# A change to a kernel

A Trainium2 kernel in Tile. Each change is traced through the code before it is run; then its result is given, and at the end why.

## The inputs

From the reference program:

~~~python
D_MODEL = 1024
BATCH = 1
SEQ = 1024
DEPTH = 1
SSM_HEADS = 16
SSM_HEAD_DIM = 64
SSM_WIDTH = SSM_HEADS * SSM_HEAD_DIM
SSM_GROUPS = 2
SSM_STATE = 128
CONV_WIDTH = 4
CHUNK = 128
CONV_DIM = SSM_WIDTH + 2 * SSM_GROUPS * SSM_STATE
ATT_HEADS = 16
ATT_HEAD_DIM = 64
ATT_WIDTH = ATT_HEADS * ATT_HEAD_DIM
Q_BLOCK = 128
MIX_WIDTH = SSM_WIDTH + ATT_WIDTH
D_FF = 4 * D_MODEL
SPLITS = [SSM_WIDTH,
          SSM_WIDTH + CONV_DIM,
          SSM_WIDTH + CONV_DIM + SSM_HEADS,
          SSM_WIDTH + CONV_DIM + SSM_HEADS + ATT_WIDTH,
          SSM_WIDTH + CONV_DIM + SSM_HEADS + 2 * ATT_WIDTH,
          SSM_WIDTH + CONV_DIM + SSM_HEADS + 3 * ATT_WIDTH]
IN_COLS = SPLITS[-1] + ATT_HEADS
DEEPNORM_ALPHA = (2.0 * DEPTH) ** 0.25
DEEPNORM_BETA = (8.0 * DEPTH) ** -0.25
LN_EPS = 1e-5
RMS_EPS = 1e-5
kernel_name = "hymba_ssd_fox_deepnorm_adaln"
_drawn_inputs = setup_inputs
def setup_inputs(seed: int = 0) -> dict:
    key = jax.random.key(seed)
    ks = jax.random.split(key, 24)
    f32 = jnp.float32
    nrm = lambda k, shape, s: jax.random.normal(k, shape, f32) * s
    dt0 = jnp.exp(jax.random.uniform(ks[6], (DEPTH, SSM_HEADS), f32,
                                     np.log(1e-3).astype(np.float32), np.log(1e-1).astype(np.float32)))
    return {
        "x": nrm(ks[0], (BATCH, SEQ, D_MODEL), 1.0),
        "c": nrm(ks[1], (BATCH, D_MODEL), 1.0),
        "w_ada": nrm(ks[2], (DEPTH, D_MODEL, 6 * D_MODEL), 0.5 * D_MODEL ** -0.5),
        "b_ada": nrm(ks[3], (DEPTH, 6 * D_MODEL), 0.01),
        "w_in": nrm(ks[4], (DEPTH, D_MODEL, IN_COLS), D_MODEL ** -0.5),
        "conv_w": nrm(ks[5], (DEPTH, CONV_WIDTH, CONV_DIM), CONV_WIDTH ** -0.5),
        "conv_b": nrm(ks[7], (DEPTH, CONV_DIM), 0.01),
        "dt_bias": dt0 + jnp.log(-jnp.expm1(-dt0)),
        "a_log": jnp.log(jax.random.uniform(ks[8], (DEPTH, SSM_HEADS), f32, 1.0, 16.0)),
        "d_skip": 1.0 + nrm(ks[9], (DEPTH, SSM_HEADS), 0.1),
        "ssm_norm_w": 1.0 + nrm(ks[10], (DEPTH, SSM_WIDTH), 0.05),
        "f_bias": jax.random.uniform(ks[11], (DEPTH, ATT_HEADS), f32, 1.0, 4.0),
        "attn_norm_w": 1.0 + nrm(ks[12], (DEPTH, ATT_WIDTH), 0.05),
        "w_out": nrm(ks[13], (DEPTH, MIX_WIDTH, D_MODEL), DEEPNORM_BETA * MIX_WIDTH ** -0.5),
        "ln1_g": 1.0 + nrm(ks[14], (DEPTH, D_MODEL), 0.05),
        "ln1_b": nrm(ks[15], (DEPTH, D_MODEL), 0.01),
        "w_ff_in": nrm(ks[16], (DEPTH, D_MODEL, D_FF), D_MODEL ** -0.5),
        "w_ff_out": nrm(ks[17], (DEPTH, D_FF, D_MODEL), DEEPNORM_BETA * D_FF ** -0.5),
        "ln2_g": 1.0 + nrm(ks[18], (DEPTH, D_MODEL), 0.05),
        "ln2_b": nrm(ks[19], (DEPTH, D_MODEL), 0.01),
    }
def setup_inputs(seed=0):
    import zlib
    import numpy as np
    out = dict(_drawn_inputs(seed))
    spreads = {}
    factors = {'b_ada': 3.593,
     'conv_b': 8.0,
     'ssm_norm_w': 3.402,
     'attn_norm_w': 3.369,
     'ln1_b': 5.587,
     'ln2_b': 5.694}
    for name, (base, spread) in spreads.items():
        noise = np.random.default_rng([zlib.crc32(name.encode()), seed]).standard_normal(out[name].shape)
        drawn = base * np.exp(spread * noise) if base else spread * noise
        out[name] = __import__('jax').numpy.asarray(drawn.astype(out[name].dtype))
    for name, factor in factors.items():
        out[name] = (out[name] * factor).astype(out[name].dtype)
    return out
~~~

## The kernel

This version passes the check below.

~~~python
from contextlib import ExitStack, contextmanager
import concourse.bass as bass
import concourse.tile as tile
from concourse import mybir
from concourse.masks import make_identity
from concourse._compat import with_exitstack
F32 = mybir.dt.float32
F32R = mybir.dt.float32r
BF16 = mybir.dt.bfloat16
AF = mybir.ActivationFunctionType
ALU = mybir.AluOpType
PSUM = bass.MemoryType.PSUM
DRAM = bass.MemoryType.DRAM
P = 128
D = 1024
T = 1024
KT = D // P
TB = T // P
NH = 16
NPAIR = 8
NF = 32
ALPHA = 2.0 ** 0.25
LN_EPS = 1e-5
RMS_EPS = 1e-5
NEG = -1.0e30
TAPS = None
@with_exitstack
def layer_kernel(ctx, tc, x, xT, c, w_ada, b_ada_t, b_ada, w_in, w_dtf, conv_w, conv_b, dtf_bias,
                 a_log, d_skip, norm_w, w_out, ln1_t, ln_rows, w1, w2, out):
    nc = tc.nc
    def tap(name, t):
        if TAPS is not None and name in TAPS:
            shape = list(t.shape)
            o = nc.dram_tensor(f"tap_{name}", shape, F32, kind="ExternalOutput").ap()
            nc.sync.dma_start(out=o, in_=t)
    cst = ctx.enter_context(tc.tile_pool(name="cst", bufs=1))
    sb = ctx.enter_context(tc.tile_pool(name="sb", bufs=1))
    sm = ctx.enter_context(tc.tile_pool(name="sm", bufs=4))
    ps = ctx.enter_context(tc.tile_pool(name="ps", bufs=1, space=PSUM))
    dr = ctx.enter_context(tc.tile_pool(name="dr", bufs=1, space=DRAM))
    SLOTS = {"hx": 8, "qk": 8, "v": 4, "w": 3, "raw": 2, "P": 5, "pt": 4, "cum": 2, "misc": 3}
    def T4(tag, name, dt=F32, shape=(P, 1024)):
        return sb.tile(list(shape), dt, name=name, tag=tag, bufs=SLOTS[tag])
    def R4(tag, name, shape=(P, 1024)):
        return T4(tag, name, F32R, shape)
    PB = {"mm": 1, "S": 2, "t": 2, "o": 1}
    def PT(tag, name, shape=(P, 512), dt=F32):
        return ps.tile(list(shape), dt, name=name, tag=tag, bufs=PB[tag])
    def mm(o, l, r, start, stop):
        nc.tensor.matmul(o, l, r, start=start, stop=stop)
    def load(o, i):
        return nc.sync.dma_start(out=o, in_=i)
    store = load
    @contextmanager
    def after(ins):
        with tc.issue_after(ins.ins):
            yield
    def split(raw, hi, lo, hi_eng="pool", scale=None, lo_eng="dve"):
        if scale is None:
            if hi_eng == "pool":
                nc.gpsimd.tensor_scalar(hi, raw, 1.0, 1.0, op0=ALU.mult, op1=ALU.mult)
            elif hi_eng == "act":
                nc.scalar.copy(hi, raw)
            else:
                nc.vector.tensor_copy(hi, raw)
            eng = nc.vector if lo_eng == "dve" else nc.gpsimd
            eng.tensor_tensor(lo, raw, hi.bitcast(F32), op=ALU.subtract)
        else:
            nc.scalar.activation(hi, raw, AF.Copy, scale=scale)
            nc.vector.scalar_tensor_tensor(lo, raw, scale, hi.bitcast(F32), op0=ALU.mult, op1=ALU.subtract)
    identf = cst.tile([P, P], F32, name="identf")
    make_identity(nc, identf)
    identb = cst.tile([P, P], BF16, name="identb")
    nc.vector.tensor_copy(identb, identf)
    ones = cst.tile([P, P], F32, name="ones")
    nc.vector.memset(ones, 1.0)
    tri = cst.tile([P, P], F32, name="tri")
    nc.gpsimd.affine_select(tri, ones, pattern=[[1, P]], compare_op=ALU.is_ge, fill=0.0, base=0,
                            channel_multiplier=-1)
    maskf = cst.tile([P, P], F32, name="maskf")
    nc.vector.memset(maskf, 0.0)
    nc.gpsimd.affine_select(maskf, maskf, pattern=[[-1, P]], compare_op=ALU.is_ge, fill=NEG, base=0,
                            channel_multiplier=1)
    maskb = cst.tile([P, P], BF16, name="maskb")
    nc.vector.tensor_copy(maskb, maskf)
    mhalf = cst.tile([P, 8], F32, name="mhalf")
    nc.vector.memset(mhalf, -0.5)
    sgn = cst.tile([P, 32], F32, name="sgn")
    nc.vector.memset(sgn[:, :16], 1.0)
    nc.vector.memset(sgn[:, 16:], -1.0)
    c_sb = cst.tile([P, KT], F32, name="c_sb")
    load(c_sb, c)
    c_act = cst.tile([P, KT], F32, name="c_act")
    nc.scalar.activation(c_act, c_sb, AF.Silu)
    b_t = cst.tile([P, 48], F32, name="b_t")
    load(b_t, b_ada_t)
    cw = cst.tile([P, 12, 4], F32, name="cw")
    load(cw, conv_w)
    cb_ = cst.tile([P, 12], F32, name="cb_")
    load(cb_, conv_b)
    dsk = cst.tile([P, 8], F32, name="dsk")
    load(dsk, d_skip)
    nw = cst.tile([P, 16], F32, name="nw")
    load(nw, norm_w)
    l1t = cst.tile([P, 16], F32, name="l1t")
    load(l1t, ln1_t)
    dtfb = cst.tile([P, 32], F32, name="dtfb")
    load(dtfb, dtf_bias.partition_broadcast(P))
    alog = cst.tile([P, 16], F32, name="alog")
    load(alog, a_log.partition_broadcast(P))
    SH1, SC1, G1, SH2, SC2, G2 = range(6)
    mod_t = cst.tile([P, 6, KT], F32, name="mod_t")
    def ada_sum(sec, j, tag, name):
        raw = T4(tag, "raw_ada", shape=(P, KT, P))
        load(raw, w_ada[sec * 8 + j])
        nc.gpsimd.tensor_tensor(raw, raw, c_act.unsqueeze(2).broadcast_to([P, KT, P]), op=ALU.mult)
        red = sb.tile([P, P], F32, name="ada_red", tag="q2", bufs=4)
        nc.vector.tensor_reduce(red, raw.rearrange("p k c -> p c k"), axis=mybir.AxisListType.X, op=ALU.add)
        return red
    hT = []
    def h_tile(j):
        pst = PT(("t", "o")[j % 2], "ada_ps", (P, 2))
        if j < 4:
            raw = T4("pt", "raw_ada", shape=(P, KT, P))
            load(raw, w_ada[SC1 * 8 + j])
            for k in range(KT):
                mm(pst[:, 0:1], raw[:, k, :], c_act[:, k:k + 1], k == 0, k == KT - 1)
        else:
            mm(pst[:, 0:1], ada_sum(SC1, j, ("P", "pt")[j % 2], "r"), ones[:, 0:1], True, True)
        mm(pst[:, 1:2], ada_sum(SH1, j, ("P", "pt")[j % 2], "r"), ones[:, 0:1], True, True)
        nc.vector.scalar_tensor_tensor(mod_t[:, SC1, j:j + 1], pst[:, 0:1], 1.0, b_t[:, 8 + j:9 + j],
                                       op0=ALU.add, op1=ALU.add)
        nc.vector.tensor_tensor(mod_t[:, SH1, j:j + 1], pst[:, 1:2], b_t[:, j:j + 1], op=ALU.add)
        xt = T4("v", "xt")
        load(xt, xT[j * P:(j + 1) * P, :])
        nc.scalar.activation(xt, xt, AF.Identity, scale=mod_t[:, SC1, j:j + 1], bias=mod_t[:, SH1, j:j + 1])
        t = sb.tile([P, 2, T], F32R, name="h_hl", tag="hx", bufs=SLOTS["hx"])
        split(xt, t[:, 0, :], t[:, 1, :], "act")
        hT.append((t[:, 0, :], t[:, 1, :]))
    g_rows = {}
    gsum = {}
    def ada_rest(sec, j):
        red = ada_sum(sec, j, "raw", "r")
        pst = PT("mm", "adar_ps", (P, P))
        if sec in (G1, G2):
            mm(pst, ones, red, True, True)
            if j == 0:
                gsum[sec] = dr.tile([P, 1024], F32, name=f"grow{sec}")
            g = sb.tile([P, P], F32, name="ada_g", tag="q2", bufs=4)
            nc.vector.tensor_copy(g, pst)
            load(gsum[sec][:, j * P:(j + 1) * P], g)
        else:
            mm(pst[:, 0:1], red, ones[:, 0:1], True, True)
            nc.vector.tensor_tensor(mod_t[:, sec, j:j + 1], pst[:, 0:1], b_t[:, sec * 8 + j:sec * 8 + j + 1], op=ALU.add)
    rest = [(s, j) for s in (SC2, SH2, G2, G1) for j in range(8)]
    def ada_some(n):
        for _ in range(min(n, len(rest))):
            ada_rest(*rest.pop(0))
    def w_prep(src, hi_eng="pool", tag="w"):
        raw = T4("raw", "raw_w", shape=(P, KT, P))
        ld = load(raw, src)
        w = []
        for kh in range(2):
            t = R4(tag, "w_hl", (P, 2, 4, P))
            split(raw[:, kh * 4:kh * 4 + 4, :], t[:, 0], t[:, 1], hi_eng)
            w.append(t)
        return w, ld
    def wk_(w, k):
        return w[k // 4][:, 0, k % 4, :], w[k // 4][:, 1, k % 4, :]
    def proj(w, half, M=P, o=None, tag="mm", ks=range(KT)):
        if o is None:
            o = PT(tag, "mm_ps")
        ts = slice(half * 512, half * 512 + 512)
        for k in ks:
            whi, wlo = wk_(w, k)
            mm(o[:M], whi, hT[k][0][:, ts], k == 0, False)
            mm(o[:M], whi, hT[k][1][:, ts], False, False)
            mm(o[:M], wlo, hT[k][0][:, ts], False, k == KT - 1)
        return o
    h_tile(0)
    dtf_w = T4("misc", "dtf_w", shape=(P, KT, 32))
    load(dtf_w, w_dtf)
    dtf_t = R4("misc", "dtf_hl", (P, 2, KT, 32))
    split(dtf_w, dtf_t[:, 0], dtf_t[:, 1], "dve")
    ZI, XI, QI, KI, VI = 0, 8, 20, 28, 36
    w_first = [w_prep(w_in[XI + 8], "dve")[0]]
    for j in range(1, KT):
        h_tile(j)
    dtf_raw = T4("misc", "dtf_raw")
    for half in range(2):
        o = proj([dtf_t[:, :, 0:4, :], dtf_t[:, :, 4:8, :]], half, 32, tag=("mm", "o")[half])
        nc.vector.tensor_copy(dtf_raw[:32, half * 512:half * 512 + 512], o[:32])
    tp = PT("t", "t_ps", (P, 8, 32))
    for b in range(TB):
        nc.tensor.transpose(tp[:, b, :], dtf_raw[:32, b * P:(b + 1) * P], identf[:32, :32])
    dtn = cst.tile([P, 8, 32], F32, name="dtn")
    nc.vector.tensor_tensor(dtn, tp, dtfb.unsqueeze(1).broadcast_to([P, 8, 32]), op=ALU.add)
    nc.vector.tensor_tensor(dtn, dtn, sgn.unsqueeze(1).broadcast_to([P, 8, 32]), op=ALU.mult)
    wk = T4("misc", "wk", shape=(P, 4, 256))
    u, s_, s2, q_ = (wk[:, i, :] for i in range(4))
    av = dtn.rearrange("p a b -> p (a b)")
    nc.vector.scalar_tensor_tensor(u, av, -1.0, av, op0=ALU.mult, op1=ALU.min)
    nc.scalar.activation(u, u, AF.Exp)
    nc.vector.tensor_scalar(s_, u, 2.0, None, op0=ALU.add)
    nc.vector.reciprocal(s_, s_)
    nc.vector.tensor_tensor(s_, s_, u, op=ALU.mult)
    nc.vector.tensor_tensor(s2, s_, s_, op=ALU.mult)
    nc.vector.tensor_scalar(q_, s2, 1.0 / 15.0, None, op0=ALU.mult)
    for n in (13, 11, 9, 7, 5, 3):
        nc.vector.scalar_tensor_tensor(q_, q_, 1.0 / n, s2, op0=ALU.add, op1=ALU.mult)
    nc.vector.scalar_tensor_tensor(q_, q_, 1.0, s_, op0=ALU.add, op1=ALU.mult)
    nc.vector.tensor_scalar(u, av, 0.0, None, op0=ALU.max)
    nc.vector.scalar_tensor_tensor(av, q_, 2.0, u, op0=ALU.mult, op1=ALU.add)
    an = cst.tile([P, 16], F32, name="an")
    nc.scalar.activation(an, alog, AF.Exp)
    al = cst.tile([P, 8, 32], F32, name="al")
    nc.vector.tensor_scalar(an, an, -1.0, None, op0=ALU.mult)
    nc.vector.tensor_tensor(al[:, :, :16], dtn[:, :, :16], an.unsqueeze(1).broadcast_to([P, 8, 16]), op=ALU.mult)
    nc.vector.tensor_copy(al[:, :, 16:], dtn[:, :, 16:])
    csp = PT("t", "cs_ps", (P, 8, 32))
    mm(csp.rearrange("p a b -> p (a b)"), tri, al.rearrange("p a b -> p (a b)"), True, True)
    ttp = PT("o", "tt_ps", (P, 8, 32))
    mm(ttp.rearrange("p a b -> p (a b)"), ones, al.rearrange("p a b -> p (a b)"), True, True)
    cs = cst.tile([P, 8, 32], F32, name="cs")
    tot = cst.tile([P, 8, 32], F32, name="tot")
    nc.vector.tensor_copy(tot, ttp)
    nc.vector.tensor_copy(cs, csp)
    off = cst.tile([P, 8, 16], F32, name="off")
    nc.vector.tensor_copy(off[:, 0, :], tot[:, 0, 16:])
    for b in range(1, 7):
        nc.vector.tensor_tensor(off[:, b, :], off[:, b - 1, :], tot[:, b, 16:], op=ALU.add)
    nc.vector.tensor_tensor(cs[:, 1:, 16:], cs[:, 1:, 16:], off[:, 0:7, :], op=ALU.add)
    dte = cst.tile([P, 8, 16], F32, name="dte")
    nc.vector.tensor_tensor(dte, tot[:, :, :16], cs[:, :, :16], op=ALU.subtract)
    nc.scalar.activation(dte, dte, AF.Exp)
    etot = cst.tile([P, 8, 16], F32, name="etot")
    nc.scalar.activation(etot, tot[:, :, :16], AF.Exp)
    rows = T4("misc", "rows")
    for hb in range(2):
        rp = PT("t", "r_ps")
        for b in range(4):
            nc.tensor.transpose(rp[:32, b * P:(b + 1) * P], cs[:, hb * 4 + b, :], identf)
        nc.vector.tensor_copy(rows[:32, hb * 512:hb * 512 + 512], rp[:32])
    rowd = dr.tile([32, T], F32, name="rowd")
    load(rowd, rows[:32])
    def conv_tile(i, utag, atag, w=None, pst=None):
        if w is None:
            w, _ = w_prep(w_in[XI + i])
        u = T4(utag, "conv_u")
        a = T4(atag, "conv_a")
        for half in range(2):
            hs = slice(half * 512, half * 512 + 512)
            o = proj(w, half, o=None if pst is None else pst[:, hs], tag=("mm", "o")[half])
            nc.scalar.copy(u[:, hs], o)
            nc.scalar.activation(a[:, hs], o, AF.Identity, bias=cb_[:, i:i + 1], scale=cw[:, i, 3:4])
        for tapi in (2, 1, 0):
            s = 3 - tapi
            nc.vector.scalar_tensor_tensor(a[:, s:], u[:, :T - s], cw[:, i, tapi:tapi + 1], a[:, s:],
                                           op0=ALU.mult, op1=ALU.add)
        nc.scalar.activation(a, a, AF.Silu)
        return a
    def z_tile(i):
        w, _ = w_prep(w_in[ZI + i])
        z = T4("qk", "z_s")
        for half in range(2):
            o = proj(w, half, tag=("mm", "o")[half])
            nc.scalar.activation(z[:, half * 512:half * 512 + 512], o, AF.Silu)
        return z
    persist = ["P", "P", "P", "P", "P", "pt"]
    CT, BN, CBM = [], [], []
    def group_prep(g):
        wb = w_first[0] if g == 0 else None
        bT = conv_tile(8 + g, "qk", "qk", wb, PT("S", "b_ps", (P, 1024)) if g == 0 else None)
        cT = conv_tile(10 + g, "qk", persist[3 * g], None, PT("S", "c_ps", (P, 1024)) if g == 0 else None)
        bn = T4(persist[3 * g + 1], "b_nat", shape=(P, 8, P))
        cbm = T4(persist[3 * g + 2], "cbm", shape=(P, 8, P))
        btp = PT("S", "s2_ps", (P, 8, P))
        for b in range(8):
            nc.tensor.transpose(btp[:, b, :], bT[:, b * P:(b + 1) * P], identf)
        nc.scalar.copy(bn, btp)
        cbp = PT("S", "s2_ps", (P, 8, P))
        for b in range(8):
            mm(cbp[:, b, :], bT[:, b * P:(b + 1) * P], cT[:, b * P:(b + 1) * P], True, True)
        nc.vector.tensor_tensor(cbm, cbp, tri.unsqueeze(1).broadcast_to([P, 8, P]), op=ALU.mult)
        CT.append(cT)
        BN.append(bn)
        CBM.append(cbm)
    yd = dr.tile([16, P, T], F32, name="yd")
    def ssd(p, xs, z):
        g = p // 4
        h0 = 2 * p
        xp = PT("S", "s2_ps", (P, 8, P))
        for b in range(8):
            nc.tensor.transpose(xp[:, b, :], xs[:, b * P:(b + 1) * P], identf)
        xc = T4("qk", "xc", shape=(P, 8, 2, 64))
        xd = T4("qk", "xd", shape=(P, 8, 2, 64))
        nc.vector.tensor_tensor(xc, xp.rearrange("p c (h d) -> p c h d", h=2),
                                dtn[:, :, h0:h0 + 2].unsqueeze(3).broadcast_to([P, 8, 2, 64]), op=ALU.mult)
        nc.gpsimd.tensor_tensor(xd, xc, dte[:, :, h0:h0 + 2].unsqueeze(3).broadcast_to([P, 8, 2, 64]), op=ALU.mult)
        stp = PT("S", "s2_ps", (P, 8, P))
        for b in range(7):
            mm(stp[:, b, :], BN[g][:, b, :], xd[:, b, :, :].rearrange("p h d -> p (h d)"), True, True)
        pv = T4("pt", "prev", shape=(P, 8, P))
        nc.vector.memset(pv[:, 0, :], 0.0)
        for b in range(7):
            for h in range(2):
                hs = slice(h * 64, h * 64 + 64)
                nc.vector.scalar_tensor_tensor(pv[:, b + 1, hs], pv[:, b, hs], etot[:, b, h0 + h:h0 + h + 1],
                                               stp[:, b, hs], op0=ALU.mult, op1=ALU.add)
        ea = T4("misc", "ea")
        for h in range(2):
            load(ea[h * 64:h * 64 + 64, :], rowd[h0 + h:h0 + h + 1, :].broadcast_to([64, T]))
        nc.scalar.activation(ea, ea, AF.Exp)
        yo = PT("S", "s2_ps", (P, 8, P))
        for b in range(8):
            mm(yo[:, b, :], pv[:, b, :], CT[g][:, b * P:(b + 1) * P], True, True)
        nc.vector.tensor_tensor(ea, yo.rearrange("p c d -> p (c d)"), ea, op=ALU.mult)
        ydg = PT("S", "s2_ps", (P, 8, P))
        for h in range(2):
            ar = T4("cum", "arow", shape=(P, 8, P))
            load(ar.rearrange("p c l -> p (c l)"), rowd[h0 + h:h0 + h + 1, :].broadcast_to([P, T]))
            sc = T4("v", "scores", shape=(P, 8, P))
            nc.gpsimd.tensor_tensor(sc, ar, cs[:, :, h0 + h:h0 + h + 1].broadcast_to([P, 8, P]), op=ALU.subtract)
            nc.vector.tensor_scalar(sc, sc, 0.0, None, op0=ALU.min)
            nc.scalar.activation(sc, sc, AF.Exp)
            nc.vector.tensor_tensor(sc, sc, CBM[g], op=ALU.mult)
            for b in range(8):
                mm(ydg[h * 64:h * 64 + 64, b, :], xc[:, b, h, :], sc[:, b, :], True, True)
        nc.vector.tensor_tensor(ea, ydg.rearrange("p c d -> p (c d)"), ea, op=ALU.add)
        nc.vector.scalar_tensor_tensor(ea, xs, dsk[:, p:p + 1], ea, op0=ALU.mult, op1=ALU.add)
        if p == 0:
            tap("ssdy0", ea)
        nc.vector.tensor_tensor(ea, ea, z, op=ALU.mult)
        store(yd[p], ea)
    group_prep(0)
    xz = [(conv_tile(0, "qk", "qk"), z_tile(0))]
    for p in range(NPAIR):
        wn = w_prep(w_in[XI + p + 1])[0] if p + 1 < NPAIR else None
        ssd(p, *xz[p])
        if p + 1 < NPAIR:
            xz.append((conv_tile(p + 1, "qk", "qk", wn), z_tile(p + 1)))
        if p == 1:
            group_prep(1)
        ada_some(2)
    marks = {}
    def qkv(p, st):
        ws = [w_prep(w_in[QI + p])]
        for n, idx, scale in (("q", KI + p, 0.125), ("k", VI + p, 1.0), ("v", None, None)):
            w, _ = ws[-1]
            if idx is not None:
                ws.append(w_prep(w_in[idx]))
                marks["w"] = ws[-1][1]
                st[n] = ts = [R4("qk", f"{n}_st") for _ in range(2)]
            else:
                vT = T4("misc", "vT")
                st["v"] = []
            for half in range(2):
                hs = slice(half * 512, half * 512 + 512)
                o = PT("mm" if p or half else "o", "mm_ps")
                proj(w, half, o=o, ks=range(0, 4))
                yield
                proj(w, half, o=o, ks=range(4, 8))
                if idx is not None:
                    e = sm.tile([P, 512], F32, name="qk_e", tag="o_half", bufs=2)
                    nc.scalar.activation(e, o, AF.Copy, scale=scale)
                    for h in range(2):
                        mine = slice(h * 64, h * 64 + 64)
                        other = slice(64 - h * 64, 128 - h * 64)
                        t = ts[h]
                        nc.gpsimd.tensor_scalar(t[mine, hs], e[mine, :], 1.0, 1.0, op0=ALU.mult, op1=ALU.mult)
                        nc.vector.tensor_tensor(t[other, hs], e[mine, :], t[mine, hs].bitcast(F32), op=ALU.subtract)
                else:
                    nc.scalar.copy(vT[:, hs], o)
                yield
        for half in range(2):
            vt = R4("v", "v_s", (P, 4, 2, P))
            o = PT("t", "t_ps", (P, 4, 2, 64))
            for b in range(4):
                nc.tensor.transpose(o[:, b, :, :].rearrange("p h d -> p (h d)"),
                                    vT[:, (half * 4 + b) * P:(half * 4 + b + 1) * P], identf)
            nc.scalar.copy(vt[:, :, :, 0:64], o)
            nc.vector.tensor_tensor(vt[:, :, :, 64:128], o, vt[:, :, :, 0:64].bitcast(F32), op=ALU.subtract)
            st["v"].append(vt)
            yield
    def probs(st, h, g, cum):
        q1, k = st["q"][h], st["k"][h]
        t0 = 2 * g * P
        q2 = sb.tile([P, 256], F32R, name="q2", tag="q2", bufs=4)
        store(q2[0:64, :].bitcast(F32), q1[64:128, t0:t0 + 256].bitcast(F32))
        store(q2[64:128, :].bitcast(F32), q1[0:64, t0:t0 + 256].bitcast(F32))
        out = []
        for i in range(2):
            tb = 2 * g + i
            W = (tb + 1) * P
            if g >= 2:
                sp = PT("S", "s_ps", (P, 1024))
                pt = T4("P", "probs")[:, :W]
            elif i == 0:
                sp2 = PT("S", "s_ps", (P, 1024))
                pt2 = T4("P", "probs")
                sp, pt = sp2, pt2[:, :W]
            else:
                sp, pt = sp2[:, 512:], pt2[:, W - P:2 * W - P]
            for s0 in range(0, W, 512):
                s1 = min(W, s0 + 512)
                last = s1 == W
                mm(sp[:, s0:s1], q1[:, tb * P:(tb + 1) * P], k[:, s0:s1], True, False)
                mm(sp[:, s0:s1], q2[:, i * P:(i + 1) * P], k[:, s0:s1], False, not last)
                if last:
                    mm(sp[:, tb * P:W], identb, maskb, False, True)
            m = sm.tile([P, 4], F32, name="m", tag="m", bufs=8)
            nc.vector.tensor_tensor_reduce(out=pt, in0=sp[:, :W], in1=cum[:, :W], op0=ALU.add,
                                           op1=ALU.max, scale=1.0, scalar=-3.0e38, accum_out=m[:, 0:1])
            nc.vector.tensor_scalar(m[:, 1:2], m[:, 0:1], -1.0, None, op0=ALU.mult)
            nc.scalar.activation(pt, pt, AF.Exp, bias=m[:, 1:2], scale=1.0, accum_out=m[:, 2:3])
            nc.vector.reciprocal(m[:, 3:4], m[:, 2:3])
            nc.gpsimd.tensor_scalar(pt, pt, m[:, 3:4], 1.0, op0=ALU.mult, op1=ALU.mult)
            out.append(pt)
        return out
    def weigh(st, h, g, pts, og):
        for cc in range(g + 1):
            last = cc == g
            n = 384 if last else 512
            tp = PT("t", "t_ps")
            blocks = [(0, 0, 0), (0, 1, 128)] + ([(1, 1, 256)] if last else [(1, 0, 256), (1, 1, 384)])
            for sbi, ti, at in blocks:
                s = 2 * cc + sbi
                nc.tensor.transpose(tp[:, at:at + P], pts[ti][:, s * P:(s + 1) * P], identf)
            hl = R4("pt", "pt_hl", (P, 2, 512))
            nc.scalar.copy(hl[:, 0, :n], tp[:, :n])
            nc.vector.tensor_tensor(hl[:, 1, :n], tp[:, :n], hl[:, 0, :n].bitcast(F32), op=ALU.subtract)
            for sbi in range(2):
                s = 2 * cc + sbi
                lv = st["v"][s // 4][:, s % 4, h, :]
                for e in range(2):
                    if last and sbi == 1:
                        mm(og[:, 128:256], lv, hl[:, e, 256:384], False, e == 1)
                    else:
                        mm(og, lv, hl[:, e, sbi * 256:sbi * 256 + 256], cc == 0 and sbi == 0 and e == 0, False)
    def finish(p, g, o, yT):
        gs = slice(g * 256, g * 256 + 256)
        for h in range(2):
            mine = slice(h * 64, h * 64 + 64)
            other = slice(64 - h * 64, 128 - h * 64)
            ot = sm.tile([P, 256], F32, name="o_half", tag="o_half", bufs=2)
            nc.scalar.copy(ot[mine, :], o[other, h, :])
            nc.vector.tensor_tensor(yT[mine, gs], o[mine, h, :], ot[mine, :], op=ALU.add)
        if g == 3:
            if p == 0:
                tap("yatt0", yT)
            store(yd[8 + p], yT)
    PIECES = (1, 1, 2, 3)
    sts = [dict() for _ in range(NPAIR)]
    for _ in qkv(0, sts[0]):
        pass
    units = [(p, g, h) for p in range(NPAIR) for g in range(4) for h in range(2)]
    cums = {}
    ys = {}
    def start(unit):
        p, g, h = unit
        if g == 0 and h == 0:
            for hh in range(2):
                cum = T4("cum", "cumrow")
                marks["cum"] = load(cum, rowd[16 + 2 * p + hh:17 + 2 * p + hh, :].broadcast_to([P, T]))
                cums[hh] = cum
            ys[p] = T4("misc", "y_attT")
        return probs(sts[p], h, g, cums[h])
    pts = start(units[0])
    fill = None
    ops = None
    for n, (p, g, h) in enumerate(units):
        if g == 0 and h == 0:
            fill = qkv(p + 1, sts[p + 1]) if p + 1 < NPAIR else iter(())
        if g == 3 and h == 1:
            for _ in fill:
                pass
        nxt = start(units[n + 1]) if n + 1 < len(units) else None
        for _ in range(PIECES[g]):
            next(fill, None)
        if h == 0:
            ops = PT("o", "o_ps", (P, 2, 256))
        weigh(sts[p], h, g, pts, ops[:, h, :])
        if h == 1:
            finish(p, g, ops, ys[p])
            if g in (1, 3):
                ada_some(1)
        pts = nxt
    def mod_row(sec, tag, name):
        g = T4(tag, name)
        bb = T4("misc", "b_row")
        load(g, gsum[sec])
        load(bb, b_ada[sec * 1024:(sec + 1) * 1024].unsqueeze(0).broadcast_to([P, 1024]))
        nc.vector.scalar_tensor_tensor(g, g, 1.0, bb, op0=ALU.add, op1=ALU.add)
        return g
    def row(i, tag, name):
        r = T4(tag, name) if tag != "hx" else sb.tile([P, 1024], F32, name=name, tag="hx", bufs=SLOTS["hx"])
        load(r, ln_rows[i:i + 1, :].broadcast_to([P, 1024]))
        return r
    with after(marks["cum"]):
        g1row = mod_row(G1, "P", "g1row")
        ln1g = row(0, "P", "ln1g")
        ln1b = row(1, "P", "ln1b")
    def wout_prep(k, tag):
        raw = T4("raw", "raw_o")
        load(raw, w_out[k * P:(k + 1) * P, :])
        if tag == "hx":
            t = sb.tile([P, 2, 1024], F32R, name="wo_hl", tag="hx", bufs=SLOTS["hx"])
            hi, lo = t[:, 0, :], t[:, 1, :]
        else:
            hi = R4(tag, "wo_hi")
            lo = R4(tag, "wo_lo")
        nc.gpsimd.tensor_scalar(raw, raw, nw[:, k:k + 1], 1.0, op0=ALU.mult, op1=ALU.mult)
        split(raw, hi, lo, "act", lo_eng="pool")
        return hi, lo
    def y_block(part, tb, rtag, tag):
        raw = T4(rtag, "y_raw", shape=(P, KT, P))
        marks["y"] = load(raw, yd[part * 8:part * 8 + 8, :, tb * P:(tb + 1) * P].rearrange("k p t -> p k t"))
        hi = R4(tag, "y_hi", (P, KT, P))
        lo = R4(tag, "y_lo", (P, KT, P))
        split(raw, hi, lo, "act", lo_eng="pool" if part else "dve")
        nc.scalar.activation(raw, raw, AF.Square)
        red = sb.tile([P, P], F32, name="sq_red", tag="q2", bufs=4)
        nc.vector.tensor_reduce(red, raw.rearrange("p k t -> p t k"), axis=mybir.AxisListType.X, op=ALU.add)
        o = PT("t", "rms_ps", (P, 2))
        mm(o[:, 0:1], red, ones[:, 0:1], True, True)
        r = sm.tile([P, 2], F32, name="r_rms", tag="r_rms", bufs=4)
        nc.vector.tensor_scalar(r[:, 0:1], o[:, 0:1], 1.0 / 1024.0, RMS_EPS, op0=ALU.mult, op1=ALU.add)
        nc.gpsimd.tensor_tensor(r[:, 1:2], r[:, 0:1], mhalf[:, 0:1], op=ALU.pow)
        return hi, lo, r[:, 1:2]
    def out_mm(y, wo):
        o = PT("S", "s_ps", (P, 1024))
        yhi, ylo, _ = y
        for half in range(2):
            ds = slice(half * 512, half * 512 + 512)
            for k in range(KT):
                mm(o[:, ds], yhi[:, k, :], wo[k][0][:, ds], k == 0, False)
                mm(o[:, ds], yhi[:, k, :], wo[k][1][:, ds], False, False)
                mm(o[:, ds], ylo[:, k, :], wo[k][0][:, ds], False, k == KT - 1)
        return o
    with after(marks["w"]):
        wo = [wout_prep(k, "hx") for k in range(KT)]
    u0d = dr.tile([TB, P, D], F32, name="u0d")
    for tb in range(TB):
        y = y_block(0, tb, "raw", "qk")
        xt = T4("misc", "x_nat")
        load(xt, x[tb * P:(tb + 1) * P, :])
        o = out_mm(y, wo)
        u = T4("misc", "u0")
        nc.vector.scalar_tensor_tensor(u, o, y[2], g1row, op0=ALU.mult, op1=ALU.mult)
        nc.vector.scalar_tensor_tensor(u, xt, ALPHA, u, op0=ALU.mult, op1=ALU.add)
        store(u0d[tb], u)
    g2t = cst.tile([P, 8], F32, name="g2t")
    b2t = cst.tile([P, 8], F32, name="b2t")
    nc.vector.scalar_tensor_tensor(g2t, mod_t[:, SC2, :], 1.0, l1t[:, 0:8], op0=ALU.add, op1=ALU.mult)
    nc.vector.scalar_tensor_tensor(b2t, mod_t[:, SC2, :], 1.0, l1t[:, 8:16], op0=ALU.add, op1=ALU.mult)
    nc.vector.tensor_tensor(b2t, b2t, mod_t[:, SH2, :], op=ALU.add)
    def norm(u, act=False):
        st = sm.tile([P, 2, 6], F32, name="bn", tag="bn", bufs=2)
        mv = sm.tile([P, 4], F32, name="mv", tag="mv", bufs=2)
        for i in range(2):
            nc.vector.bn_stats(st[:, i, :], u[:, i * 512:i * 512 + 512])
        nc.vector.bn_aggr(mv[:, 0:2], st)
        nc.vector.tensor_scalar(mv[:, 2:3], mv[:, 1:2], LN_EPS, None, op0=ALU.add)
        nc.gpsimd.tensor_tensor(mv[:, 3:4], mv[:, 2:3], mhalf[:, 0:1], op=ALU.pow)
        if act:
            nc.vector.scalar_tensor_tensor(mv[:, 2:3], mv[:, 0:1], -1.0, mv[:, 3:4], op0=ALU.mult, op1=ALU.mult)
            nc.scalar.activation(u, u, AF.Identity, bias=mv[:, 2:3], scale=mv[:, 3:4])
        else:
            nc.vector.tensor_scalar(u, u, mv[:, 0:1], mv[:, 3:4], op0=ALU.subtract, op1=ALU.mult)
    wtags = ["qk"] * 4 + ["v"] * 2 + ["P", "w"]
    with after(marks["y"]):
        wo = [wout_prep(8 + k, wtags[k]) for k in range(KT)]
    x2d = dr.tile([TB, P, D], F32, name="x2d")
    h2 = [[[sb.tile([P, 4, 512], F32R, name="h2_hl", tag="hx", bufs=SLOTS["hx"]) for _ in range(2)]
           for _ in range(2)] for _ in range(2)]
    for tb in range(TB):
        y = y_block(1, tb, "cum", "pt")
        u = T4("misc", "u1")
        u0 = T4("misc", "u0")
        load(u0, u0d[tb])
        o = out_mm(y, wo)
        nc.vector.scalar_tensor_tensor(u, o, y[2], g1row, op0=ALU.mult, op1=ALU.mult)
        nc.vector.tensor_tensor(u, u, u0, op=ALU.add)
        norm(u)
        ts = slice(tb % 4 * P, (tb % 4 + 1) * P)
        for hb in range(2):
            tp = PT("t", "t_ps")
            ht = sm.tile([P, 4, P], F32, name="h2_t", tag="o_half", bufs=2)
            for b in range(4):
                k = hb * 4 + b
                bs = slice(b * P, (b + 1) * P)
                nc.tensor.transpose(tp[:, bs], u[:, k * P:(k + 1) * P], identf)
                nc.scalar.activation(ht[:, b, :], tp[:, bs], AF.Identity, bias=b2t[:, k:k + 1], scale=g2t[:, k:k + 1])
            hi, lo = h2[tb // 4][hb]
            split(ht, hi[:, :, ts], lo[:, :, ts], "act")
        store(x2d[tb], u)
    acctags = ["pt"] * 4 + ["P"] * 2 + ["cum"] + ["misc"]
    acc = [None] * TB
    with after(marks["y"]):
        g2row = mod_row(G2, "cum", "g2row")
    def ff1(f):
        with after(marks["y"]):
            w, _ = w_prep(w1[f], tag=("w", "misc")[f % 2])
        ahi = R4("qk", "a_hi")
        alo = R4("qk", "a_lo")
        for half in range(2):
            hs = slice(half * 512, half * 512 + 512)
            o = PT(("mm", "t", "o", "t")[(2 * f + half) % 4], "mm_ps")
            for k in range(KT):
                xhi, xlo = (t[:, k % 4, :] for t in h2[half][k // 4])
                whi, wlo = wk_(w, k)
                mm(o, whi, xhi, k == 0, False)
                mm(o, whi, xlo, False, False)
                mm(o, wlo, xhi, False, k == KT - 1)
            r = sm.tile([P, 512], F32, name="ffr", tag="o_half", bufs=2)
            nc.scalar.activation(r, o, AF.Relu)
            nc.gpsimd.tensor_tensor(r, r, r, op=ALU.mult)
            nc.scalar.copy(ahi[:, hs], r)
            nc.vector.tensor_tensor(alo[:, hs], r, ahi[:, hs].bitcast(F32), op=ALU.subtract)
        return ahi, alo
    def w2_prep(f, tag):
        raw = T4("raw", "raw_w2")
        with after(marks["y"]):
            load(raw, w2[f * P:(f + 1) * P, :])
        nc.gpsimd.tensor_tensor(raw, raw, g2row, op=ALU.mult)
        hi = R4(tag, "w2_hi")
        lo = R4(tag, "w2_lo")
        split(raw, hi, lo, "act")
        return hi, lo
    groups = [2] * 14 + [4]
    f = 0
    for gi, gf in enumerate(groups):
        final = gi == len(groups) - 1
        a = []
        w = []
        for i in range(gf):
            a.append(ff1(f))
            w.append(w2_prep(f, "v" if i < 2 else "P" if i == 2 else "w"))
            f += 1
        if final:
            with after(marks["y"]):
                ln2g = row(2, "hx", "ln2g")
                ln2b = row(3, "hx", "ln2b")
        for tb in range(TB):
            ts = slice(tb * P, (tb + 1) * P)
            if gi == 0:
                acc[tb] = T4(acctags[tb], "ffacc")
                load(acc[tb], x2d[tb])
                nc.gpsimd.tensor_tensor(acc[tb], acc[tb], ln1g, op=ALU.mult)
                nc.gpsimd.tensor_tensor(acc[tb], acc[tb], ln1b, op=ALU.add)
            o = PT("S", "s_ps", (P, 1024))
            for half in range(2):
                ds = slice(half * 512, half * 512 + 512)
                for i in range(gf):
                    mm(o[:, ds], a[i][0][:, ts], w[i][0][:, ds], i == 0, False)
                    mm(o[:, ds], a[i][0][:, ts], w[i][1][:, ds], False, False)
                    mm(o[:, ds], a[i][1][:, ts], w[i][0][:, ds], False, i == gf - 1)
            u = acc[tb]
            if gi == 0:
                nc.vector.scalar_tensor_tensor(u, u, ALPHA, o, op0=ALU.mult, op1=ALU.add)
            else:
                nc.vector.tensor_tensor(u, u, o, op=ALU.add)
            if final:
                norm(u, act=True)
                nc.gpsimd.tensor_tensor(u, u, ln2g, op=ALU.mult)
                nc.vector.tensor_tensor(u, u, ln2b, op=ALU.add)
                store(out[ts, :], u)
_OUTS = [((1024, 1024), "float32")]
def prepare(inputs):
    import numpy as np
    n = {k: np.asarray(v) for k, v in inputs.items()}
    cc = np.ascontiguousarray
    def cols(w, first, count):
        return w[:, first:first + count * 128].reshape(8, 128, count, 128).transpose(2, 1, 0, 3)
    x = n["x"][0]
    w_in = n["w_in"][0]
    zc, xb, dtc, qc = 0, 1024, 2560, 2576
    fc = qc + 3 * 1024
    order = np.concatenate([cols(w_in, zc, 8), cols(w_in, xb, 12), cols(w_in, qc, 24)], axis=0)
    w_dtf = np.concatenate([w_in[:, dtc:dtc + 16], w_in[:, fc:fc + 16]], axis=1)
    t8 = lambda v: v.reshape(-1, 128).T
    return {
        "x": cc(x),
        "xT": cc(x.T),
        "c": cc(t8(n["c"][0])),
        "w_ada": cc(cols(n["w_ada"][0], 0, 48)),
        "b_ada_t": cc(t8(n["b_ada"][0])),
        "b_ada": cc(n["b_ada"][0]),
        "w_in": cc(order),
        "w_dtf": cc(w_dtf.reshape(8, 128, 32).transpose(1, 0, 2)),
        "conv_w": cc(n["conv_w"][0].reshape(4, 12, 128).transpose(2, 1, 0)),
        "conv_b": cc(t8(n["conv_b"][0])),
        "dtf_bias": cc(np.concatenate([n["dt_bias"][0], n["f_bias"][0]])),
        "a_log": cc(n["a_log"][0]),
        "d_skip": cc(t8(np.repeat(n["d_skip"][0], 64))),
        "norm_w": cc(t8(np.concatenate([n["ssm_norm_w"][0], n["attn_norm_w"][0]]))),
        "w_out": cc(n["w_out"][0]),
        "ln1_t": cc(t8(np.concatenate([n["ln1_g"][0], n["ln1_b"][0]]))),
        "ln_rows": cc(np.stack([n["ln1_g"][0], n["ln1_b"][0], n["ln2_g"][0], n["ln2_b"][0]])),
        "w1": cc(cols(n["w_ff_in"][0], 0, 32)),
        "w2": cc(n["w_ff_out"][0]),
    }
def kernel(**inputs):
    import concourse.bacc as bacc
    from concourse.bass_utils import run_bass_kernel_spmd
    nc = bacc.Bacc("TRN2", target_bir_lowering=False, num_devices=1)
    laid = prepare(inputs)
    arrays, args = {}, []
    for name, a in laid.items():
        arrays[f"in_{name}_dram"] = a
        args.append(nc.dram_tensor(f"in_{name}_dram", a.shape, mybir.dt.from_np(a.dtype), kind="ExternalInput").ap())
    for i, (shape, dtype) in enumerate(_OUTS):
        args.append(nc.dram_tensor(f"out_{i}_dram", shape, F32, kind="ExternalOutput").ap())
    with tile.TileContext(nc, schedule_with_timeline_sim=True) as tc:
        layer_kernel(tc, *args)
    r = run_bass_kernel_spmd(nc, [arrays], core_ids=[0])
    return r.results[0]["out_0_dram"].reshape(1, 1024, 1024)
~~~

## The check

Each version is built for the chip and then run in the instruction-level simulator with its race detector on. The run must end, and the outputs must be finite and agree with the reference within bounds. A version can fail by a data race, a semaphore race, a deadlock, NaN or inf, wrong values, a read of memory that it has not written, or a refusal by the build. The simulator fills memory that was never written with NaN and refuses most reads of bytes that still belong to an earlier tile. Tile gives a tile its slot at its first write; tiles of one tag take their slots in the order in which the code first writes them, while other ready work may be reordered; a deadlock over slots is found when the kernel is built. The race detector takes semaphore waits and drains, with what follows from them, as order. Queue order serves between TensorE's matmuls and transposes, except in the row-tile case below; on another engine it does not order a compute instruction's write after an earlier compute instruction's read, whatever the distance. It also counts as data races, when nothing orders them, two engines on one PSUM bank and 32-partition quadrant, reads included; two matmuls from different row tiles of one tiling mode into one bank and quadrant; and two Pool instructions in which different Q7 cores both read or both write the same 16 partitions, the cores being counted from each operand's start partition. A wait on an engine's compute instruction covers its earlier compute instructions. Most reads of SBUF or PSUM bytes last written under another tensor's name are refused, padding included.

## Change 1, to the kernel above

~~~diff
--- before.py
+++ after.py
@@ -449,7 +449,88 @@
             if p == 0:
                 tap("yatt0", yT)
             store(yd[8 + p], yT)
-    PIECES = (1, 1, 2, 3)
+    def mod_row(sec, tag, name):
+        g = T4(tag, name)
+        bb = T4("misc", "b_row")
+        load(g, gsum[sec])
+        load(bb, b_ada[sec * 1024:(sec + 1) * 1024].unsqueeze(0).broadcast_to([P, 1024]))
+        nc.vector.scalar_tensor_tensor(g, g, 1.0, bb, op0=ALU.add, op1=ALU.add)
+        return g
+    def row(i, tag, name):
+        r = T4(tag, name) if tag != "hx" else sb.tile([P, 1024], F32, name=name, tag="hx", bufs=SLOTS["hx"])
+        load(r, ln_rows[i:i + 1, :].broadcast_to([P, 1024]))
+        return r
+    def wout_prep(k, tag):
+        raw = T4("raw", "raw_o")
+        load(raw, w_out[k * P:(k + 1) * P, :])
+        if tag == "hx":
+            t = sb.tile([P, 2, 1024], F32R, name="wo_hl", tag="hx", bufs=SLOTS["hx"])
+            hi, lo = t[:, 0, :], t[:, 1, :]
+        else:
+            hi = R4(tag, "wo_hi")
+            lo = R4(tag, "wo_lo")
+        if k % 2:
+            nc.gpsimd.tensor_scalar(raw, raw, nw[:, k:k + 1], 1.0, op0=ALU.mult, op1=ALU.mult)
+            split(raw, hi, lo, "act", lo_eng="pool")
+        else:
+            split(raw, hi, lo, scale=nw[:, k:k + 1])
+        return hi, lo
+    def y_block(part, tb, rtag):
+        raw = T4(rtag, "y_raw", shape=(P, KT, P))
+        marks["y", part, tb] = load(raw, yd[part * 8:part * 8 + 8, :, tb * P:(tb + 1) * P].rearrange("k p t -> p k t"))
+        parts = []
+        for kh in range(2):
+            t = R4("w", "y_hl", (P, 2, 4, P))
+            split(raw[:, kh * 4:kh * 4 + 4, :], t[:, 0], t[:, 1], "act", lo_eng="pool" if part else "dve")
+            parts.append(t)
+        nc.scalar.activation(raw, raw, AF.Square)
+        red = sb.tile([P, P], F32, name="sq_red", tag="q2", bufs=4)
+        nc.vector.tensor_reduce(red, raw.rearrange("p k t -> p t k"), axis=mybir.AxisListType.X, op=ALU.add)
+        o = PT("t", "rms_ps", (P, 2))
+        mm(o[:, 0:1], red, ones[:, 0:1], True, True)
+        r = sm.tile([P, 2], F32, name="r_rms", tag="r_rms", bufs=4)
+        nc.vector.tensor_scalar(r[:, 0:1], o[:, 0:1], 1.0 / 1024.0, RMS_EPS, op0=ALU.mult, op1=ALU.add)
+        nc.gpsimd.tensor_tensor(r[:, 1:2], r[:, 0:1], mhalf[:, 0:1], op=ALU.pow)
+        return parts, r[:, 1:2]
+    def out_mm(o, y, wo, half, ks):
+        ds = slice(half * 512, half * 512 + 512)
+        for k in ks:
+            yhi, ylo = y[0][k // 4][:, 0, k % 4, :], y[0][k // 4][:, 1, k % 4, :]
+            mm(o, yhi, wo[k][0][:, ds], k == 0, False)
+            mm(o, yhi, wo[k][1][:, ds], False, False)
+            mm(o, ylo, wo[k][0][:, ds], False, k == KT - 1)
+    u0d = dr.tile([TB, P, D], F32, name="u0d")
+    def out_ssm(part1):
+        with after(marks["w"]):
+            wo = [wout_prep(k, "hx") for k in range(KT)]
+        y = y_block(0, 0, "raw")
+        g1row = mod_row(G1, "v", "g1row")
+        part1["g1row"] = g1row
+        for tb in range(TB):
+            xt = T4("misc", "x_nat")
+            u = T4("misc", "u0")
+            nxt = None
+            for half in range(2):
+                ds = slice(half * 512, half * 512 + 512)
+                o = PT("mm", "mm_ps")
+                out_mm(o, y, wo, half, range(0, 4))
+                yield
+                if half == 0:
+                    load(xt, x[tb * P:(tb + 1) * P, :])
+                    nxt = y_block(0, tb + 1, "raw") if tb + 1 < TB else None
+                out_mm(o, y, wo, half, range(4, 8))
+                nc.vector.scalar_tensor_tensor(u[:, ds], o, y[1], g1row[:, ds], op0=ALU.mult, op1=ALU.mult)
+                yield
+            nc.vector.scalar_tensor_tensor(u, xt, ALPHA, u, op0=ALU.mult, op1=ALU.add)
+            store(u0d[tb], u)
+            y = nxt
+            if tb == 3:
+                tags = ["qk"] * 4 + ["pt"] * 2 + ["v", "P"]
+                with after(marks["y", 0, 4]):
+                    part1["wo"] = [wout_prep(8 + k, tags[k]) for k in range(KT)]
+    PIECES = {p: (1, 1, 2, 3) for p in range(NPAIR)}
+    PIECES[6] = (3, 2, 2, 0)
+    part1 = {}
     sts = [dict() for _ in range(NPAIR)]
     for _ in qkv(0, sts[0]):
         pass
@@ -470,12 +551,12 @@
     ops = None
     for n, (p, g, h) in enumerate(units):
         if g == 0 and h == 0:
-            fill = qkv(p + 1, sts[p + 1]) if p + 1 < NPAIR else iter(())
-        if g == 3 and h == 1:
+            fill = qkv(p + 1, sts[p + 1]) if p + 1 < NPAIR else out_ssm(part1)
+        if g == 3 and h == 1 and p + 1 < NPAIR:
             for _ in fill:
                 pass
         nxt = start(units[n + 1]) if n + 1 < len(units) else None
-        for _ in range(PIECES[g]):
+        for _ in range(PIECES[p][g]):
             next(fill, None)
         if h == 0:
             ops = PT("o", "o_ps", (P, 2, 256))
@@ -485,70 +566,6 @@
             if g in (1, 3):
                 ada_some(1)
         pts = nxt
-    def mod_row(sec, tag, name):
-        g = T4(tag, name)
-        bb = T4("misc", "b_row")
-        load(g, gsum[sec])
-        load(bb, b_ada[sec * 1024:(sec + 1) * 1024].unsqueeze(0).broadcast_to([P, 1024]))
-        nc.vector.scalar_tensor_tensor(g, g, 1.0, bb, op0=ALU.add, op1=ALU.add)
-        return g
-    def row(i, tag, name):
-        r = T4(tag, name) if tag != "hx" else sb.tile([P, 1024], F32, name=name, tag="hx", bufs=SLOTS["hx"])
-        load(r, ln_rows[i:i + 1, :].broadcast_to([P, 1024]))
-        return r
-    with after(marks["cum"]):
-        g1row = mod_row(G1, "P", "g1row")
-        ln1g = row(0, "P", "ln1g")
-        ln1b = row(1, "P", "ln1b")
-    def wout_prep(k, tag):
-        raw = T4("raw", "raw_o")
-        load(raw, w_out[k * P:(k + 1) * P, :])
-        if tag == "hx":
-            t = sb.tile([P, 2, 1024], F32R, name="wo_hl", tag="hx", bufs=SLOTS["hx"])
-            hi, lo = t[:, 0, :], t[:, 1, :]
-        else:
-            hi = R4(tag, "wo_hi")
-            lo = R4(tag, "wo_lo")
-        nc.gpsimd.tensor_scalar(raw, raw, nw[:, k:k + 1], 1.0, op0=ALU.mult, op1=ALU.mult)
-        split(raw, hi, lo, "act", lo_eng="pool")
-        return hi, lo
-    def y_block(part, tb, rtag, tag):
-        raw = T4(rtag, "y_raw", shape=(P, KT, P))
-        marks["y"] = load(raw, yd[part * 8:part * 8 + 8, :, tb * P:(tb + 1) * P].rearrange("k p t -> p k t"))
-        hi = R4(tag, "y_hi", (P, KT, P))
-        lo = R4(tag, "y_lo", (P, KT, P))
-        split(raw, hi, lo, "act", lo_eng="pool" if part else "dve")
-        nc.scalar.activation(raw, raw, AF.Square)
-        red = sb.tile([P, P], F32, name="sq_red", tag="q2", bufs=4)
-        nc.vector.tensor_reduce(red, raw.rearrange("p k t -> p t k"), axis=mybir.AxisListType.X, op=ALU.add)
-        o = PT("t", "rms_ps", (P, 2))
-        mm(o[:, 0:1], red, ones[:, 0:1], True, True)
-        r = sm.tile([P, 2], F32, name="r_rms", tag="r_rms", bufs=4)
-        nc.vector.tensor_scalar(r[:, 0:1], o[:, 0:1], 1.0 / 1024.0, RMS_EPS, op0=ALU.mult, op1=ALU.add)
-        nc.gpsimd.tensor_tensor(r[:, 1:2], r[:, 0:1], mhalf[:, 0:1], op=ALU.pow)
-        return hi, lo, r[:, 1:2]
-    def out_mm(y, wo):
-        o = PT("S", "s_ps", (P, 1024))
-        yhi, ylo, _ = y
-        for half in range(2):
-            ds = slice(half * 512, half * 512 + 512)
-            for k in range(KT):
-                mm(o[:, ds], yhi[:, k, :], wo[k][0][:, ds], k == 0, False)
-                mm(o[:, ds], yhi[:, k, :], wo[k][1][:, ds], False, False)
-                mm(o[:, ds], ylo[:, k, :], wo[k][0][:, ds], False, k == KT - 1)
-        return o
-    with after(marks["w"]):
-        wo = [wout_prep(k, "hx") for k in range(KT)]
-    u0d = dr.tile([TB, P, D], F32, name="u0d")
-    for tb in range(TB):
-        y = y_block(0, tb, "raw", "qk")
-        xt = T4("misc", "x_nat")
-        load(xt, x[tb * P:(tb + 1) * P, :])
-        o = out_mm(y, wo)
-        u = T4("misc", "u0")
-        nc.vector.scalar_tensor_tensor(u, o, y[2], g1row, op0=ALU.mult, op1=ALU.mult)
-        nc.vector.scalar_tensor_tensor(u, xt, ALPHA, u, op0=ALU.mult, op1=ALU.add)
-        store(u0d[tb], u)
     g2t = cst.tile([P, 8], F32, name="g2t")
     b2t = cst.tile([P, 8], F32, name="b2t")
     nc.vector.scalar_tensor_tensor(g2t, mod_t[:, SC2, :], 1.0, l1t[:, 0:8], op0=ALU.add, op1=ALU.mult)
@@ -567,19 +584,22 @@
             nc.scalar.activation(u, u, AF.Identity, bias=mv[:, 2:3], scale=mv[:, 3:4])
         else:
             nc.vector.tensor_scalar(u, u, mv[:, 0:1], mv[:, 3:4], op0=ALU.subtract, op1=ALU.mult)
-    wtags = ["qk"] * 4 + ["v"] * 2 + ["P", "w"]
-    with after(marks["y"]):
-        wo = [wout_prep(8 + k, wtags[k]) for k in range(KT)]
+    for _ in fill:
+        pass
+    wo = part1["wo"]
+    g1row = part1["g1row"]
     x2d = dr.tile([TB, P, D], F32, name="x2d")
     h2 = [[[sb.tile([P, 4, 512], F32R, name="h2_hl", tag="hx", bufs=SLOTS["hx"]) for _ in range(2)]
            for _ in range(2)] for _ in range(2)]
     for tb in range(TB):
-        y = y_block(1, tb, "cum", "pt")
+        y = y_block(1, tb, "cum")
         u = T4("misc", "u1")
         u0 = T4("misc", "u0")
         load(u0, u0d[tb])
-        o = out_mm(y, wo)
-        nc.vector.scalar_tensor_tensor(u, o, y[2], g1row, op0=ALU.mult, op1=ALU.mult)
+        o = PT("S", "s_ps", (P, 1024))
+        for half in range(2):
+            out_mm(o[:, half * 512:half * 512 + 512], y, wo, half, range(KT))
+        nc.vector.scalar_tensor_tensor(u, o, y[1], g1row, op0=ALU.mult, op1=ALU.mult)
         nc.vector.tensor_tensor(u, u, u0, op=ALU.add)
         norm(u)
         ts = slice(tb % 4 * P, (tb % 4 + 1) * P)
@@ -594,13 +614,13 @@
             hi, lo = h2[tb // 4][hb]
             split(ht, hi[:, :, ts], lo[:, :, ts], "act")
         store(x2d[tb], u)
-    acctags = ["pt"] * 4 + ["P"] * 2 + ["cum"] + ["misc"]
+    acctags = ["pt"] * 4 + ["P"] * 3 + ["cum"]
     acc = [None] * TB
-    with after(marks["y"]):
+    with after(marks["y", 1, 7]):
         g2row = mod_row(G2, "cum", "g2row")
     def ff1(f):
-        with after(marks["y"]):
-            w, _ = w_prep(w1[f], tag=("w", "misc")[f % 2])
+        with after(marks["y", 1, 7]):
+            w, _ = w_prep(w1[f], tag=("w", "P")[f % 2])
         ahi = R4("qk", "a_hi")
         alo = R4("qk", "a_lo")
         for half in range(2):
@@ -620,7 +640,7 @@
         return ahi, alo
     def w2_prep(f, tag):
         raw = T4("raw", "raw_w2")
-        with after(marks["y"]):
+        with after(marks["y", 1, 7]):
             load(raw, w2[f * P:(f + 1) * P, :])
         nc.gpsimd.tensor_tensor(raw, raw, g2row, op=ALU.mult)
         hi = R4(tag, "w2_hi")
@@ -635,19 +655,14 @@
         w = []
         for i in range(gf):
             a.append(ff1(f))
-            w.append(w2_prep(f, "v" if i < 2 else "P" if i == 2 else "w"))
+            w.append(w2_prep(f, "v" if i < 2 else "misc" if i == 2 else "w"))
             f += 1
         if final:
-            with after(marks["y"]):
+            with after(marks["y", 1, 7]):
                 ln2g = row(2, "hx", "ln2g")
                 ln2b = row(3, "hx", "ln2b")
         for tb in range(TB):
             ts = slice(tb * P, (tb + 1) * P)
-            if gi == 0:
-                acc[tb] = T4(acctags[tb], "ffacc")
-                load(acc[tb], x2d[tb])
-                nc.gpsimd.tensor_tensor(acc[tb], acc[tb], ln1g, op=ALU.mult)
-                nc.gpsimd.tensor_tensor(acc[tb], acc[tb], ln1b, op=ALU.add)
             o = PT("S", "s_ps", (P, 1024))
             for half in range(2):
                 ds = slice(half * 512, half * 512 + 512)
@@ -656,8 +671,21 @@
                     mm(o[:, ds], a[i][0][:, ts], w[i][1][:, ds], False, False)
                     mm(o[:, ds], a[i][1][:, ts], w[i][0][:, ds], False, i == gf - 1)
             u = acc[tb]
+            if gi == 1 and tb == 0:
+                with after(marks["y", 1, 7]):
+                    ln1g = row(0, "misc", "ln1g")
+                    ln1b = row(1, "misc", "ln1b")
+                nc.gpsimd.tensor_scalar(ln1g, ln1g, ALPHA, 1.0, op0=ALU.mult, op1=ALU.mult)
+                nc.gpsimd.tensor_scalar(ln1b, ln1b, ALPHA, 1.0, op0=ALU.mult, op1=ALU.mult)
+            if gi == tb + 1:
+                x2 = T4("misc", "x2")
+                load(x2, x2d[tb])
+                nc.gpsimd.tensor_tensor(x2, x2, ln1g, op=ALU.mult)
+                nc.gpsimd.tensor_tensor(x2, x2, ln1b, op=ALU.add)
+                nc.gpsimd.tensor_tensor(u, u, x2, op=ALU.add)
             if gi == 0:
-                nc.vector.scalar_tensor_tensor(u, u, ALPHA, o, op0=ALU.mult, op1=ALU.add)
+                u = acc[tb] = T4(acctags[tb], "ffacc")
+                nc.scalar.copy(u, o)
             else:
                 nc.vector.tensor_tensor(u, u, o, op=ALU.add)
             if final:
~~~

### Trace

1. The hunks in order.
   - Hunk 1 moves `mod_row`, `row` and `wout_prep` ahead of the attention loop. `y_block` now uses two `"w"` tiles. `out_mm` takes its PSUM target. The generator `out_ssm` uses tags hx, raw, w, v, misc, q2 and PSUM mm, t. `PIECES` becomes per-head-pair.
   - Hunk 2: the fill for p = 7 becomes `out_ssm(part1)`, and it is not drained at g = 3.
   - Hunk 3 removes the old definitions and the old first out-projection.
   - Hunk 4: `for _ in fill` drains the generator after the loop; part 1 takes `wo` and `g1row` from `part1`.
   - Later hunks: `acctags`, ff1 tags w/P, w2 tags v/misc/w, and the ln1 term added later through misc.

2. Does `PIECES[6] = (3, 2, 2, 0)` finish `qkv(7)` in time? Nexts are 6 + 4 + 4 = 14. `qkv` yields 3·2·2 = 12, plus 2 for v, so 14. The drain at (6,3,1) completes it before `start((7,0,0))`. Closed by `if g == 3 and h == 1 and p + 1 < NPAIR`.

3. Where does `out_ssm` stand at each unit of p = 7? Nexts are 1+1, 1+1, 2+2, 3+3 = 14. Each tb has four yields: after half 0 k 0-3, after half 0 k 4-7, then the same for half 1. After g = 1 the count is 4, the end of tb 0. After g = 3 the count is 14: tb 3, after half 0 k 4-7. Half 1 of tb 3 comes on next 15, in the post-loop drain.

4. Are the first allocations serviceable at (7,0,0)? The hx slots were last read by `proj` in `qkv(7)`, already emitted. For `g1row` in v, the two `vt` of p = 6 were last read by `weigh` in (6,3,1), also emitted. In misc, `b_row`, `xt`, `u`, then `y_attT` of p = 7 (first written in `finish`) need at most three live slots. These close.

5. Is `gsum[G1]` complete when `mod_row(G1, "v", "g1row")` reads it? `rest` holds SC2, SH2, G2, G1, 32 entries. The SSD loop takes 2 per p, 16 in all (SC2, SH2). Attention takes one at g = 1 and one at g = 3 per p: G2 in p = 0..3, G1 in p = 4..7. So `ada_rest(G1, 6)` is emitted at (7,1,1) and `ada_rest(G1, 7)` at (7,3,1). `mod_row` runs before the first yield, at (7,0,0). `load(g, gsum[sec])` therefore reads columns 768 to 1023 of the DRAM tile before any write to them is emitted. Tile orders the later writes behind the read, so no race arises; the read meets never-written bytes. This is a certain fault if the build succeeds.

6. Does the rolling `y`/`nxt` pair fit `"w": 3`? `y` holds two tiles, and `nxt` needs two more. The first `nxt` tile takes the third slot. The second must wait until `y`'s kh = 0 tile is released, and its last read is `out_mm(o, y, wo, 1, range(0, 4))`. That is emitted after `nxt`, so the wait resolves only if half 1 k 0-3 can run without anything of `nxt` having finished.

7. What does the wait in `nxt` hold back? `split` for kh = 1 reads `raw[:, 4:8]` and writes the waiting tile. `nc.scalar.activation(raw, raw, AF.Square)` overwrites `raw`, so it follows that split. `tensor_reduce(red, ...)` then first-writes `sq_red`, tag q2. `rms_ps` in tag t follows. Later first writes in q2 and t therefore queue behind half 1 k 0-3 of the current tb.

8. Does half 1 of tb 0 depend on those? It needs `o = PT("mm", ...)`, one slot, freed by the half 0 `scalar_tensor_tensor` from `y[1]` and `g1row`. No mm tile lies between the halves: the first `ada_some` of p = 7 falls after yield 4. Probs `q2` tiles and `t_ps` wait, but half 1 uses neither. TensorE work that is ready may be scheduled ahead. Tb 0 passes, and so do tb 1 and tb 2, whose halves have no `ada_some` between them.

9. Tb 3 is different. At (7,3,1), next 14 emits `nxt = y_block(0, 4, "raw")`, finishes half 0 and yields. Then `finish` runs and `ada_some(1)` emits `ada_rest(G1, 7)` before half 1. The order of first writes is:
   - w: y3 tiles A, B; y4 tiles C, D. With three slots, D needs A or B released, A by half 1 k 0-3 and B by half 1 k 4-7 of tb 3.
   - q2: `sq_red` of y4, then `ada_red` of (G1, 7).
   - mm (one slot): `o` of tb 3 half 0, then `adar_ps`, then `o` of tb 3 half 1.

10. Can any link be skipped? `adar_ps` is first written by `mm(pst, ones, red, True, True)`, which needs `ada_red`. `ada_red` is first written after `sq_red` of y4, by tag order. `sq_red` needs Square, which needs the split into D. D needs half 1 of tb 3. Half 1 first-writes its `o` after `adar_ps` in tag mm. The chain closes on itself: D → half 1 `o` → `adar_ps` → `ada_red` → `sq_red` → Square → D. Reordering other ready work does not help, since every link is either a data dependence or the order within a tag. Free q2 slots do not matter either, because the order of first writes binds.

11. Could C and D both be placed early? A and B are both still read by half 1 (k 0-3 from A, k 4-7 from B), so neither is free. `qkv(7)`'s w tiles are long released and add no slot. Three slots less two leaves one for C. The cycle stands. The middle trip at (7,1,1) lacks it because yield 4 lies after both halves of tb 0.

12. Remaining places, briefly. Part 1 `wo` tags (8 qk, 4 pt, 2 v, 2 P) are allocated in next 17, after the loop, when attention's tiles have had all their reads emitted. `split(raw, hi, lo, scale=nw[:, k:k + 1])` uses ScalarE and VectorE with a per-partition SBUF scale, which the Trainium skill allows. `nc.scalar.copy(u, o)` reads PSUM from ScalarE, also allowed there. ALPHA on ln1g and ln1b reproduces ALPHA·(x2·g + b). In the last group the third w2 pair in misc finds `ln1g` and `ln1b` finished, since the last `x2` is at gi = 8. No further fault found.

13. Two faults hold on every schedule. The cycle in steps 9 and 10 is met while the build allocates slots. The early read of `gsum[G1]` in step 5 would show only when simulated. The forecast is a deadlock over slots found at build: `ada_rest(G1, 7)` sits between the two halves of tb 3 while y4 waits for a `"w"` slot.

Verdict before the run: it deadlocks (chance of passing: 2 in 100).

### Result

The version deadlocked.

~~~text
DeadlockException: Deadlock detected!
Tile y_hl_8554 (needed by I-8555, InstTensorCopy from kernel.py::63) is waiting for a slot of tag 'w' of pool 'sb' (bufs=3); all of that tag's slots are held by y_hl_8430, y_hl_8433, y_hl_8551.
Tile raw_o_8675 (needed by I-8676, InstDMACopy from kernel.py::52) is waiting for a slot of tag 'raw' of pool 'sb' (bufs=2); all of that tag's slots are held by raw_ada_8632, y_raw_8549.
Tile x_nat_8727 (needed by I-8742, InstDMACopy from kernel.py::52) is waiting for a slot of tag 'misc' of pool 'sb' (bufs=3); all of that tag's slots are held by u0_8534, x_nat_8533, y_attT_7759.
If the tiles on a line above must be live at the same time, raise bufs= for their tag or give some of them another tag.
  line 742, in kernel: with tile.TileContext(nc, schedule_with_timeline_sim=True) as tc:
~~~

## Trying a fix

Steps 9 and 10 found it: `y_hl_8430` and `y_hl_8433` are A and B, `y_hl_8551` is C, the waiting `y_hl_8554` is D, and `raw_ada_8632` belongs to (G1, 7). Emitting `rest` before p = 7 removes `adar_ps` and cures step 5 too.

~~~diff
--- before.py
+++ after.py
@@ -565,5 +565,5 @@
             finish(p, g, ops, ys[p])
             if g in (1, 3):
-                ada_some(1)
+                ada_some(2)
         pts = nxt
     g2t = cst.tile([P, 8], F32, name="g2t")
~~~

Sixteen entries remain after the SSD loop. Four per p empty `rest` at (3,3,1), before `mod_row` reads `gsum[G1]` and before any `out_ssm` tile in mm. Each trip follows an even number of `qkv` pieces or the full drain, so no half-filled mm tile is open. The risk is more traffic in raw and q2 during p = 0 to 3, and a fault in the later parts that the build never reached. No space is added. Chance of passing: 84 in 100.

The patched version passed the check.

The run confirms that with `ada_some(2)` the build orders all instructions and the outputs agree with the reference; the patched version was not run on a chip. It cures the fault by moving the `ada_rest` calls out of p = 7, and adds no explicit dependence; it only puts their first writes in raw, q2 and mm earlier in the code order. It gives up the thinner spread of that work over p = 0 to 7. The early `gsum[G1]` read was not tested alone.

## Why change 1 failed

The deciding rule is that first writes within one tag follow code order, as the check's text states, so a tile blocked in one tag can close a loop through another. Before change 1 the first out-projection stood after the attention loop, with no `ada_rest` call left to fall between its halves.

The second fault falls under another rule: the simulator fills memory that was never written with NaN. The old place of `mod_row(G1, ...)`, after the loop, kept that read behind all of `rest`.

On a chip. The build stops while the instructions are being ordered, so no program exists and nothing reaches a chip.

The trace in hindsight. Steps 9 and 10 decided it: the forecast of a deadlock over slots at build held, at the place that they name.

Step 1's tag list for `out_ssm` leaves out qk, pt and P, which step 12 supplies. Step 10 calls every link a data dependence or the order within a tag, but the link from D to half 1 is a wait for a slot of `"w"`; the cycle stands. Recounted: 14 nexts reach tb 3 after half 0; 16 + 14 = 30 `ada_rest` calls precede p = 7, leaving `(G1, 6)` and `(G1, 7)`.

Step 5's second fault, `load(g, gsum[sec])` before columns 768 to 1023 are written, is in the code, but the build stopped before it could be simulated. The patched version lacks it: two calls per trip finish G1 at p = 3. Step 5's ordering of later writes behind the read follows from Tile's tracking of write-after-read dependences.

To carry over. When a generator interleaves work with a loop, list per tag the first writes that the loop body emits between two yields, and check whether a tile blocked inside the generator is released only by work behind them. Also count whether every producer has been emitted before a read that was moved earlier.
